# A change to a kernel

A Trainium2 kernel in raw Bass. Each change is traced through the code before it is run; then its result is given, and at the end why.

## The inputs

From the reference program:

~~~python
D_MODEL = 1024
BATCH = 1
SEQ = 512
DEPTH = 2
CONV_CH = D_MODEL // 2
CONV_K = 3
SGU_WIDTH = D_MODEL // 2
SGU_GROUPS = 4
SGU_GROUP_CH = SGU_WIDTH // SGU_GROUPS
CHUNK = 128
ATT_HEADS = 8
HEAD_DIM = 64
ATT_WIDTH = ATT_HEADS * HEAD_DIM
Q_BLOCK = 128
N_BRANCH = 3
D_FF = ((8 * D_MODEL + 3 * 256 - 1) // (3 * 256)) * 256
IN_COLS = 3 * CONV_CH + 2 * SGU_WIDTH + 3 * ATT_WIDTH + N_BRANCH * D_MODEL
EPS = 1e-6
kernel_name = "hybrid_gated_conv_sgu_stickbreaking"
_drawn_inputs = setup_inputs
def setup_inputs(seed: int = 0) -> dict:
    key = jax.random.key(seed)
    ks = jax.random.split(key, 17)
    L, D = DEPTH, D_MODEL
    nrm = lambda k, shape, s: jax.random.normal(k, shape, jnp.float32) * s
    return {
        "x": jax.random.normal(ks[0], (BATCH, SEQ, D), jnp.float32),
        "mix_norm_g": 1.0 + nrm(ks[1], (L, D), 0.02),
        "w_in": nrm(ks[2], (L, D, IN_COLS), D ** -0.5),
        "b_gate": nrm(ks[3], (L, N_BRANCH * D), 0.02),
        "conv_w": nrm(ks[4], (L, CONV_K, CONV_CH), CONV_K ** -0.5),
        "conv_b": nrm(ks[5], (L, CONV_CH), 0.02),
        "sgu_ln_g": 1.0 + nrm(ks[6], (L, SGU_WIDTH), 0.02),
        "sgu_ln_b": nrm(ks[7], (L, SGU_WIDTH), 0.02),
        "sgu_w": nrm(ks[8], (L, SGU_GROUPS, CHUNK, CHUNK), CHUNK ** -0.5),
        "sgu_b": nrm(ks[9], (L, SGU_GROUPS, CHUNK), 0.02),
        "q_norm_g": 1.0 + nrm(ks[10], (L, HEAD_DIM), 0.02),
        "k_norm_g": 1.0 + nrm(ks[11], (L, HEAD_DIM), 0.02),
        "w_branch_out": nrm(ks[12], (L, N_BRANCH, CONV_CH, D), CONV_CH ** -0.5),
        "w_o": nrm(ks[13], (L, D, D), D ** -0.5),
        "ffn_norm_g": 1.0 + nrm(ks[14], (L, D), 0.02),
        "w_gate_up": nrm(ks[15], (L, D, 2 * D_FF), D ** -0.5),
        "w_down": nrm(ks[16], (L, D_FF, D), D_FF ** -0.5),
    }
def setup_inputs(seed=0):
    import zlib
    import numpy as np
    out = dict(_drawn_inputs(seed))
    spreads = {}
    factors = {'b_gate': 7.976,
     'conv_b': 3.722,
     'sgu_ln_g': 8.0,
     'sgu_ln_b': 8.0,
     'sgu_b': 6.004,
     'q_norm_g': 8.0,
     'k_norm_g': 8.0,
     'ffn_norm_g': 2.938}
    for name, (base, spread) in spreads.items():
        noise = np.random.default_rng([zlib.crc32(name.encode()), seed]).standard_normal(out[name].shape)
        drawn = base * np.exp(spread * noise) if base else spread * noise
        out[name] = __import__('jax').numpy.asarray(drawn.astype(out[name].dtype))
    for name, factor in factors.items():
        out[name] = (out[name] * factor).astype(out[name].dtype)
    return out
~~~

## The kernel

This version passes the check below. Parts that the changes do not touch are left out, as marked.

~~~python
from contextlib import ExitStack
import concourse.bass as bass
from concourse import mybir
P = 128
T = 512
NT = T // P
D = 1024
KD = D // P
L = 2
CH = D // 2
KC = CH // P
HD = 64
PAIRS = CH // (2 * HD)
DFF = 2816
KF = DFF // P
PARTS = [(0, 8), (8, 8), (16, 6)]
EPS = 1e-6
MASKED = -1e30
C_B, C_C, C_X, C_U, C_SV, C_Q, C_K, C_V, C_G = [CH * i for i in range(8)] + [8 * CH]
RAW = 4
AHEAD = 3
NK = 2
NB = 4
UP, UA, UM, UO = 10, 8 * 3 + 6, 4 * KD, KD
UF = [2 * n + KD for _, n in PARTS]
B_P, B_A, B_M, B_O = 0, UP, UP + UA, UP + UA + UM
B_F = [B_O + UO, B_O + UO + UF[0], B_O + UO + UF[0] + UF[1]]
UL = B_F[2] + UF[2]
assert UL % RAW == 0
R_GM, R_GF, R_BG, R_CW, R_CB, R_GQ, R_GK, R_G0, NPAR = 0, 8, 16, 40, 52, 56, 57, 58, 66
Z_BLOCKS = [(0, [0]), (1, [1, 3]), (2, [2])]
Z_AT = {0: 0, 1: 0, 3: 384, 2: 0}
S_AT = {0: 0, 1: 512, 3: 896, 2: 1024}
S_COLS = [(0, 512), (512, 512), (1024, 256)]
WARM = 8
M_P, M_PAIR, M_PAIR_LAST = 2, 5, 2
M_SQ, M_SK, M_E0, M_MIX, M_E1 = range(5)
M_LAST_E0, M_LAST_MIX = 0, 1
V_TURN = [2, 3, 0, 1]
M_LAYER = M_P + (PAIRS - 1) * M_PAIR + M_PAIR_LAST + 1
CHAINS = 2 + 2 * PAIRS
F32 = mybir.dt.float32
F32R = mybir.dt.float32r
ALU = mybir.AluOpType
ACT = mybir.ActivationFunctionType
class Units:
    def __init__(self, quad, off=0):
        self.quad, self.off = quad, off
    def count(self, c, credit=0):
        return self.quad * 4 + (self.off + c + 1 + credit)
    def round(self, c, step=1):
        return self.quad * step + ((self.off + c) // 4 + 1) * step
    def slot(self, c):
        return (self.off + c) % 4
def places(l):
    q = UL // 4
    return {
        "P": Units(l * q),
        "A": lambda j: Units(l * q + (B_A // 4) + j * 2, B_A % 4),
        "M": lambda m: Units(l * q + B_M // 4 + m),
        "O": lambda i: Units(l * q + B_O // 4 + i),
        "GU": lambda p, i: Units(l * q + B_F[p] // 4 + i),
        "WD": lambda p, i: Units(l * q + (B_F[p] + 2 * PARTS[p][1]) // 4 + i),
    }
def build(nc, x, params, w_units, sgu_ln_g, sgu_ln_b, sgu_w, sgu_b, out):
    ctx = ExitStack()
    with ctx:
        plan = [(nc.sbuf_base + 31) // 32 * 32]
        def sb(name, shape, dt=F32, at=None):
            size = 4
            for n in shape[1:]:
                size *= n
            if at is None:
                at = plan[0]
                plan[0] += (size + 31) // 32 * 32
            t = nc.alloc_sbuf_tensor_at(name, shape, dt, offset=at)
            offsets[name] = at
            return t
        offsets = {}
        def sem(name):
            return ctx.enter_context(nc.semaphore(name))
# ... lines 82 to 106 left out
        S0 = sb("S0", [P, T])
        S1 = sb("S1", [P, T])
        S2 = sb("S2", [P, T])
        sq_hi = sb("sq_hi", [P, T], F32R)
        sq_lo = sb("sq_lo", [P, T], F32R, at=offsets["S2"])
        QT = sb("QT", [P, T])
        KT = sb("KT", [P, T])
# ... lines 114 to 120 left out
        over = plan[0]
        v_all = sb("v_all", [P, 2 * PAIRS, 2 * T], F32R, at=offsets["ya_hi"] + 4 * T)
        assert over == offsets["ya_hi"] + 32 * T
        q_twice = sb("q_twice", [P, 2, 2 * T], F32R)[:, :, 0:T]
        k_both = sb("k_both", [P, 2, 2 * T], F32R)[:, :, 0:T]
        q_lo = sb("q_lo", [P, 2, T], F32R)
        t_s = sb("t_s", [P, 1280])
        s_hi = sb("s_hi", [P, 1280], F32R)
        s_lo = sb("s_lo", [P, 1280], F32R)
        mid_hi = sb("mid_hi", [P, 8, T], F32R, at=over)
        mid_lo = sb("mid_lo", [P, 8, T], F32R, at=over + 8 * 4 * T)
        plan[0] = max(plan[0], over + 16 * 4 * T)
        conv_in = sb("conv_in", [P, 2 + T])
        N2 = conv_in[:, 2:2 + T]
        sq_sum, sq_one = S2[:, :], N1[:, :]
        eps = sb("eps", [P, 1])
        rt = sb("rt", [P, NT])
        ln_stats = sb("ln_stats", [P, NT, 6])
        ln_mv = sb("ln_mv", [P, NT, 2])
        ln_v = sb("ln_v", [P, NT])
        ln_r = sb("ln_r", [P, NT])
        ln_t = sb("ln_t", [P, NT])
        ln_rstd = sb("ln_rstd", [P, NT])
        par = sb("par", [P, NPAR])
        assert plan[0] <= nc.sbuf_usable_end, plan[0]
        bank = [ctx.enter_context(nc.psum_tensor(f"bank{i}", [P, T], F32)) for i in range(NB)]
        z = [ctx.enter_context(nc.psum_tensor(f"z{i}", [P, T], F32)) for i in range(3)]
        misc = ctx.enter_context(nc.psum_tensor("misc", [P, T], F32))
# ... lines 149 to 167 left out
        par_in = sem("par_in")
# ... lines 169 to 210 left out
        fold_up = sem("fold_up")
        fold_sum = sem("fold_sum")
        fold_hi = sem("fold_hi")
        suf_ok = sem("suf_ok")
        cum_done = sem("cum_done")
        a_exp = sem("a_exp")
        a_hi = sem("a_hi")
        a_lo = sem("a_lo")
        yc_half_ok = sem("yc_half_ok")
        yc_sum = sem("yc_sum")
        yc_hi_ok = sem("yc_hi_ok")
        yc_ok = sem("yc_ok")
        ya_pre = sem("ya_pre")
        ya_hi_ok = sem("ya_hi_ok")
        ya_ok = sem("ya_ok")
        u_raw = sem("u_raw")
        u_ok = sem("u_ok")
        yb_pre = sem("yb_pre")
        yb_hi_ok = sem("yb_hi_ok")
        yb_ok = sem("yb_ok")
        g_raw = sem("g_raw")
        g_sig = sem("g_sig")
        merged = sem("merged")
        yb_bank_free = sem("yb_bank_free")
        silu_in = sem("silu_in")
# ... lines 236 to 242 left out
        def _(sp):
            by_unit = w_units.rearrange("u p n -> p u n")
            def load(at, c, kc=KD):
                sp.wait_ge(unit_done, at.count(c))
                if not isinstance(at.quad, int):
                    sp.sem_inc(passed, 1)
                tile = raw[at.slot(c)][:, 0:kc, :].rearrange("p (a k) n -> p a (k n)", a=1)
                sp.dma_start(tile, by_unit[:, bass.ds(at.quad * 4 + (at.off + c), 1), 0:kc * P]
                             ).then_inc(raw_full[at.slot(c)], 16)
            def load_x(k):
                sp.dma_start(xT[:, k, :], x[:, k, :]).then_inc(x_in[k], 16)
            def load_half(c, half):
                tile = raw[c][:, :, :].rearrange("p k n -> p (k n)")[:, half * T:half * T + T]
                sp.dma_start(tile, first_units[c][:, half, :]).then_inc(raw_full[c] if half else first_in[c], 16)
# ... lines 257 to 265 left out
            for l in range(L):
                pl = places(l)
                for c in range(UP):
                    if l > 0 or c >= RAW:
                        load(pl["P"], c)
                    if l > 0 and c == 3:
                        sp.wait_ge(xg_ok, l * (2 * KD) + KD)
                        sp.dma_start(par[:, :], params[l]).then_inc(par_in, 16)
                    if c == 4:
                        sp.dma_start(ln_g[:, :], sgu_ln_g[l].partition_broadcast(P)).then_inc(ln_in, 16)
# ... lines 276 to 305 left out
        def _(pool):
            def triangle(t, keep, fill, base, mult, step):
                nc.gpsimd.affine_select(out=t, in_=t, compare_op=keep, fill=fill, base=base,
                                        pattern=[[step, P]], channel_multiplier=mult)
# ... lines 310 to 313 left out
            triangle(S2[:, 0:P], ALU.not_equal, 1.0, 0, 1, -1)
            triangle(S0[:, 0:P], ALU.is_ge, 0.0, 0, 1, -1)
            triangle(S1[:, 0:P], ALU.is_gt, MASKED, 0, -1, 1)
            pool.drain()
            pool.sem_inc(ident_ok, 1)
            def add_squares(nth):
                pool.wait_ge(sq_one_ok, (nth + 1) * KD + 2)
                nc.gpsimd.tensor_tensor(sq_sum, N0[:, :], N1[:, :], ALU.add).then_inc(sq_added, 2)
                pool.drain()
                for c in range(2, KD):
                    pool.wait_ge(sq_one_ok, (nth + 1) * KD + c + 1)
                    nc.gpsimd.tensor_tensor(sq_sum, sq_sum, (N0, N1)[c % 2][:, :], ALU.add).then_inc(sq_added, 1)
                    pool.drain()
                nc.gpsimd.tensor_copy(sq_hi[:, :], sq_sum)
                pool.drain()
                nc.gpsimd.tensor_tensor(sq_lo[:, :], sq_sum, sq_hi[:, :].bitcast(F32), ALU.subtract).then_inc(sq_ok, 1)
                pool.drain()
            pool.sem_inc(sq_added, 2)
            pool.wait_ge(consts, 1)
            for l in range(L):
                pool.wait_ge(sw_in, l * 16 + 16)
                pool.sem_inc(passed, 1)
                for g in range(KC):
                    last = nc.gpsimd.affine_select(
                        out=sw_raw[:, g, :], in_=sw_raw[:, g, :], compare_op=ALU.is_ge, fill=0.0,
                        base=0, pattern=[[1, P]], channel_multiplier=-1)
                last.then_inc(sw_masked, 1)
                pool.drain()
                pool.wait_ge(qk_raw, l * 8 + 1)
                for e in range(2):
                    other = slice(HD * (1 - e), HD * (1 - e) + HD)
                    last = nc.gpsimd.memset(q_lo[other, e, :].bitcast(F32), 0.0)
                last.then_inc(q_zero, 1)
                pool.drain()
                for half in range(2 if l + 1 < L else 1):
                    add_squares(l * 2 + half)
        @block.tensor
        def _(pe):
            mm = nc.tensor.matmul
            def unit(at, c, his, los, dsts=None, kc=KD, k0=0, ready=None, between=None):
                wh, wl = w_hi[at.slot(c)], w_lo[at.slot(c)]
                dsts = dsts or [bank[at.slot(c)]]
                per = kc // len(dsts)
                def w_hi_passes(k):
                    if ready:
                        pe.wait_ge(ready[0], ready[1] + (k + 1))
                    dst = dsts[k // per]
                    mm(dst[:, :], wh[:, k0 + k, :], his[k], start=(k % per == 0), stop=False)
                    mm(dst[:, :], wh[:, k0 + k, :], los[k], start=False, stop=False)
                def w_lo_pass(k):
                    return mm(dsts[k // per][:, :], wl[:, k0 + k, :], his[k], start=False, stop=(k % per == per - 1))
                pe.wait_ge(bank_free[at.slot(c)], at.round(c))
                pe.wait_ge(hi_done, at.count(c))
# ... lines 367 to 378 left out
            def token_parts(at, c, u, acc):
                wide = lambda t: t[at.slot(c)][:, :, :].rearrange("p k n -> p (k n)")
                wh, wl = wide(w_hi), wide(w_lo)
                def part(n, kk, x, w, first=False, last=False):
                    k = u * NK + kk
                    return mm(acc[n][:, :], x[:, k, n * P:(n + 1) * P], w[:, kk * T:(kk + 1) * T], start=first, stop=last)
                return wh, wl, part
            def token_unit(at, c, u, acc, turn, frees=None, x_count=None, between=None):
                wh, wl, part = token_parts(at, c, u, acc)
                pe.wait_ge(hi_done, at.count(c))
# ... lines 389 to 418 left out
            def turn(dst, src):
                for n in range(4):
                    last = nc.tensor.transpose(dst[:, n * P:(n + 1) * P], src(n), ident)
                return last
            def factors_turned(l):
                pe.wait_ge(chain_done, l * CHAINS + 2)
                turn(bank_rows, lambda n: rstd[:, n * P:(n + 1) * P]).then_inc(rt_turned, 1)
            def scores(h3, j_pairs, e):
                pe.wait_ge(a_exp, h3 + 3)
                pe.wait_ge(q_ok, j_pairs + 1)
                pe.wait_ge(k_ok, j_pairs + 1)
                for g, blocks in Z_BLOCKS:
                    for n, i in enumerate(blocks):
                        dst = z[g][:, Z_AT[i]:Z_AT[i] + T - P * i]
                        ks, qs = slice(P * i, P * i + P), slice(P * i, T)
                        mm(dst, k_both[:, e, ks], q_twice[:, e, qs], start=(n == 0), stop=False, skip_group_check=True)
                        last = mm(dst, k_both[:, e, ks], q_lo[:, e, qs], start=False, stop=True, skip_group_check=True)
                    last.then_inc(z_done, 1)
# ... lines 437 to 454 left out
                def value(i):
                    return v_all[:, head, i * P:i * P + P]
                def columns(i):
                    return slice(S_AT[i], S_AT[i] + T - P * i)
# ... lines 459 to 465 left out
            def head_squares(n_misc, nth):
                pe.wait_ge(qk_sq, nth)
                pe.wait_ge(misc_free, n_misc + 1)
                mm(misc[:, :], head_ones[:, :], sq_hi[:, :], start=True, stop=False)
                mm(misc[:, :], head_ones[:, :], sq_lo[:, :], start=False, stop=True).then_inc(misc_done, 1)
            def row_squares(nth, dst):
                pe.wait_ge(sq_ok, nth)
                mm(dst[:, :], neg_ones[:, :], sq_hi[:, :], start=True, stop=False)
                mm(dst[:, :], neg_ones[:, :], sq_lo[:, :], start=False, stop=True).then_inc(sq_done, 1)
            def mix(n_misc, j, l):
                pe.wait_ge(sw_ok, l + 1)
                pe.wait_ge(ln_ok, l * NT + NT)
                pe.wait_ge(misc_free, n_misc + 1)
                for n in range(NT):
                    cut = slice(n * P, (n + 1) * P)
                    mm(misc[:, cut], yb_hi[:, j, cut], sw_hi[:, j, :], start=True, stop=False)
                    mm(misc[:, cut], yb_hi[:, j, cut], sw_lo[:, j, :], start=False, stop=False)
                    last = mm(misc[:, cut], yb_lo[:, j, cut], sw_hi[:, j, :], start=False, stop=True)
                last.then_inc(misc_done, 1)
# ... lines 485 to 592 left out
                def gate_up(p, i, first=False):
                    at = pl["GU"](p, i)
                    for c in range(4):
                        unit(at, c, xh, xl, ready=(xg_ok, l * (2 * KD) + KD) if first and c == 0 else None)
                        if first and c == 1:
                            row_squares(l * 2 + 2, bank_sq)
# ... lines 599 to 616 left out
                    def down(i, c):
                        unit(pl["WD"](p, i), c, mh[:n], ml[:n], kc=n, k0=KD - n,
                             ready=(mid_ok, mids + (KD + f0)) if c == 0 else None)
# ... lines 620 to 628 left out
        def _(act):
            af = nc.scalar.activation
            def split_hi(at, c, kc=KD):
                act.wait_ge(raw_full[at.slot(c)], at.round(c, 16))
                af(w_hi[at.slot(c)][:, 0:kc, :], raw[at.slot(c)][:, 0:kc, :], ACT.Copy).then_inc(hi_done, 1)
            def rms_chain(nth, src, count, freed=None):
                act.wait_ge(chain_done, nth + 1)
                op = af(N0[:, :], src[:, :], ACT.Identity, scale=1.0 / count, bias=eps[:, 0:1])
                if freed is not None:
                    op.then_inc(freed, 1)
                act.drain()
                af(N1[:, :], N0[:, :], ACT.Ln)
                act.drain()
                af(N1[:, :], N1[:, :], ACT.Exp, scale=-0.5)
                act.drain()
                af(N2, N1[:, :], ACT.Square).then_inc(chain, 1)
            def xg_round(n_new, c, gain):
                act.wait_ge(x_new, n_new)
                af(xg_hi[:, c, :], xT[:, c, :], ACT.Copy, scale=gain).then_inc(xg_hi_ok, 1)
            def square_one(n_one, c, dst):
                act.wait_ge(sq_added, n_one)
                act.sem_inc(passed, 1)
                af(dst[:, :], xT[:, c, :].rearrange("p a t -> p (a t)"), ACT.Square).then_inc(sq_one_ok, 1)
            def q_round():
                for e in range(2):
                    own = slice(HD * e, HD * e + HD)
                    for rows in (slice(0, HD), slice(HD, P)):
                        last = af(q_twice[rows, e, :], QT[own, :], ACT.Copy)
                last.then_inc(qk_hi, 1)
            def k_round():
                for e in range(2):
                    own = slice(HD * e, HD * e + HD)
                    last = af(k_both[own, e, :], KT[own, :], ACT.Copy)
                last.then_inc(qk_hi, 1)
            def ln_exp_table():
                act.preload_act_table_set("natural_log_exp_and_others")
            def softplus_logs(h3):
                for g, (a, n) in enumerate(S_COLS):
                    act.wait_ge(z_masked, h3 + (g + 1))
                    af(t_s[:, a:a + n], z[g][:, 0:n], ACT.Abs)
                act.drain()
                for g, (a, n) in enumerate(S_COLS):
                    af(t_s[:, a:a + n], t_s[:, a:a + n], ACT.Exp, scale=-1.0)
                act.drain()
                for g, (a, n) in enumerate(S_COLS):
                    af(t_s[:, a:a + n], t_s[:, a:a + n], ACT.Ln, bias=1.0).then_inc(z_ln, 1)
            def softplus_hi(h3):
                for g, (a, n) in enumerate(S_COLS):
                    act.wait_ge(sp_ok, h3 + (g + 1))
                    af(s_hi[:, a:a + n], t_s[:, a:a + n], ACT.Copy).then_inc(sp_hi, 1)
            def fold_halves(h3):
                act.wait_ge(sp_ok, h3 + 3)
                af(fold[0:HD, :], t_s[HD:P, T:1280], ACT.Copy).then_inc(fold_up, 1)
            def fold_round(nth):
                act.wait_ge(fold_sum, nth + 1)
                af(fold_hl[0:HD, :], fold[0:HD, :], ACT.Copy).then_inc(fold_hi, 1)
            def head_square(n_raw, src):
                act.wait_ge(qk_raw, n_raw)
                af(S2[:, :], src[:, :], ACT.Square)
                af(sq_hi[:, :], src[:, :], ACT.Square).then_inc(qk_sq_hi, 1)
            def attention_exp(h3, between=None):
                for g, (a, n) in enumerate(S_COLS):
                    act.wait_ge(cum_done, h3 + (g + 1))
                    af(t_s[:, a:a + n], z[g][:, 0:n], ACT.Exp).then_inc(a_exp, 1)
                if between:
                    between()
                act.drain()
                for g, (a, n) in enumerate(S_COLS):
                    af(s_hi[:, a:a + n], t_s[:, a:a + n], ACT.Copy).then_inc(a_hi, 1)
            def yc_half(n_misc):
                act.wait_ge(misc_done, n_misc + 1)
                af(N1[0:HD, :], misc[HD:P, :], ACT.Copy).then_inc(yc_half_ok, 1)
            def yc_round(nth, j, e):
                rows = slice(HD * e, HD * e + HD)
                act.wait_ge(yc_sum, nth + 1)
                af(yc_hi[rows, bass.ds(j, 1), :].rearrange("p a t -> p (a t)"), N1[rows, :], ACT.Copy).then_inc(yc_hi_ok, 1)
            def ln_round(l, n):
                act.wait_ge(ln_pre, l * NT + n + 1)
                af(yb_hi[:, :, n * P:(n + 1) * P], (S0, S1)[n % 2][:, :].rearrange("p (g c) -> p g c", g=KC),
                   ACT.Copy).then_inc(ln_hi, 1)
            act.dma_start(par[:, :], params[0]).then_inc(par_in, 16)
            ln_exp_table()
            start = Units(0)
            def scaled_x(k):
                act.wait_ge(x_in[k], 16)
                af(xg_hi[:, k, :], xT[:, k, :], ACT.Copy, scale=par[:, R_G0 + k:R_G0 + k + 1]).then_inc(xg_hi_ok, 1)
            def square_x(k):
                af(gates[:, k, :], xT[:, k, :], ACT.Square).then_inc(sq_one_ok, 1)
            def first_split_hi(c, half):
                ks = slice(4 * half, 4 * half + 4)
                act.wait_ge(raw_full[c] if half else first_in[c], 16)
                af(w_hi[c][:, ks, :], raw[c][:, ks, :], ACT.Copy).then_inc(hi_done if half else first_hi, 1)
            act.wait_ge(par_in, 16)
            for k in range(2 * NK):
                scaled_x(k)
# ... lines 724 to 733 left out
            for l in range(L):
# ... lines 735 to 775 left out
                def values_round(turn):
                    n = V_TURN[turn]
                    if turn < NT - 1:
                        act.wait_ge(v_acc_done, l * (NT - 1) + turn + 1)
                    else:
                        act.wait_ge(unit_done, at.count(9, RAW))
                    af(v_all[:, :, n * P:n * P + HD], bank[n][:, :].rearrange("p (h d) -> p h d", d=HD), ACT.Copy,
                       scale=rt[:, n:n + 1]).then_inc(v_hi_ok, 1)
# ... lines 784 to 792 left out
                def pair(j, last, m0):
# ... lines 794 to 797 left out
                    def flat(t):
                        return t[:, bass.ds(j, 1), :].rearrange("p a t -> p (a t)")
                    def ya_round():
                        act.wait_ge(ya_pre, pairs + 1)
                        af(flat(ya_hi), S1[:, :], ACT.Copy).then_inc(ya_hi_ok, 1)
                    def gelu_u():
                        act.wait_ge(u_raw, pairs + 1)
                        af(S2[:, :], S2[:, :], ACT.Gelu).then_inc(u_ok, 1)
                    def yb_round():
                        act.wait_ge(yb_pre, pairs + 1)
                        af(flat(yb_hi), N0[:, :], ACT.Copy).then_inc(yb_hi_ok, 1)
                    if not last:
# ... lines 810 to 813 left out
                    split_hi(at, 4)
                    if last:
                        split_hi(at, 5)
                        attention_exp(h3)
                        split_hi(at, 6)
                        act.wait_ge(a_lo, h3 + 3)
                        softplus_logs(h3 + 3)
                        yc_half(m0 + M_LAST_E0)
                        fold_halves(h3 + 3)
                        softplus_hi(h3 + 3)
                        yc_round(heads, j, 0)
                        split_hi(at, 7)
                        ya_round()
                        fold_round(heads + 1)
                        gelu_u()
                        split_hi(at, 8)
                        yb_round()
                        ln_exp_table()
                        return
                    nch = l * CHAINS + (j * 2 + 3)
                    split_hi(at, 5)
                    def key_squares():
                        act.wait_ge(misc_done, m0 + M_SQ + 1)
                        head_square(heads + 4, KT)
                    attention_exp(h3, key_squares)
                    rms_chain(nch, misc, HD, misc_free)
                    if j == 0:
                        ln_round(l, 3)
# ... lines 842 to 848 left out
                    yc_half(m0 + M_E0)
                    fold_halves(h3 + 3)
                    softplus_hi(h3 + 3)
                    yc_round(heads, j, 0)
                    split_hi(at, 7)
                    fold_round(heads + 1)
                    q_round()
                    split_hi(at, 8)
                    k_round()
                    attention_exp(h3 + 3)
                    split_hi(at, 9)
                    gelu_u()
                    ya_round()
                    split_hi(at, 10)
                    yb_round()
                    ln_exp_table()
                    act.wait_ge(a_lo, h3 + 6)
                    softplus_logs(h3 + 6)
                    yc_half(m0 + M_E1)
                    fold_halves(h3 + 6)
                    yc_round(heads + 1, j, 1)
                    softplus_hi(h3 + 6)
                    fold_round(heads + 2)
                softplus_logs(l * 24)
                fold_halves(l * 24)
                softplus_hi(l * 24)
                fold_round(l * 8)
                for j in range(PAIRS - 1):
                    pair(j, False, m0 + j * M_PAIR)
                m0 = m0 + (PAIRS - 1) * M_PAIR
                pair(PAIRS - 1, True, m0)
                m0 = m0 + M_PAIR_LAST
                act.wait_ge(ya_ok, l * KC + KC)
                act.wait_ge(par_ok, l + 1)
                def merge(m, first):
                    at = pl["M"](m)
                    nm = l * KD + m
                    def sigmoid(s, gate, bias):
                        af(s[:, :], gate, ACT.Sigmoid, bias=par[:, bass.ds(m + (R_BG + bias * KD), 1)]).then_inc(g_sig, 1)
                    split_hi(at, 3, KC)
                    if first:
# ... lines 890 to 904 left out
                    act.wait_ge(merged, nm + 2)
                    af(mid_hi[:, bass.ds(m, 1), :].rearrange("p a t -> p (a t)"), N0[:, :], ACT.Copy).then_inc(mid_hi_ok, 1)
                merge(0, True)
                with act.Fori(1, KD) as m:
# ... lines 909 to 915 left out
                def gate_up(p, i, first=False):
                    at = pl["GU"](p, i)
                    f0 = PARTS[p][0]
                    for c in range(4):
# ... lines 920 to 928 left out
                        if c % 2 == 0:
                            act.wait_ge(silu_in, nf + 1)
                            af(S0[:, :], S0[:, :], ACT.Silu).then_inc(silu_ok, 1)
                        else:
                            act.wait_ge(act_pre, nf + 1)
# ... lines 934 to 955 left out
        def _(dve):
            tt, ts, stt = nc.vector.tensor_tensor, nc.vector.tensor_scalar, nc.vector.scalar_tensor_tensor
            copy = nc.vector.tensor_copy
            def split_lo(at, c, kc=KD):
                dve.wait_ge(hi_done, at.count(c))
                r, h, w = raw[at.slot(c)], w_hi[at.slot(c)], w_lo[at.slot(c)]
                tt(w[:, 0:kc, :], r[:, 0:kc, :], h[:, 0:kc, :].bitcast(F32), ALU.subtract).then_inc(lo_done, 1)
            def scaled(at, c, dst):
                dve.wait_ge(unit_done, at.count(c, RAW))
                return tt(dst, bank[at.slot(c)][:, :], rstd[:, :], ALU.mult).then_inc(bank_free[at.slot(c)], 1)
            def newton(nth, dst):
                dve.wait_ge(chain, nth + 1)
                stt(N2, N0[:, :], -0.5, N2, ALU.mult, ALU.mult)
                dve.drain()
                stt(dst, N2, 1.5, N1[:, :], ALU.add, ALU.mult).then_inc(chain_done, 1)
                dve.drain()
            def causal(h3):
                for g, blocks in Z_BLOCKS:
                    first = [Z_AT[i] // P for i in blocks]
                    dst = z[g][:, :].rearrange("p (b q) -> p b q", q=P)[:, first[0]::(first[-1] - first[0]) or NT, :]
                    dve.wait_ge(z_done, h3 + (g + 1))
                    tt(dst, dst, limit[:, :].rearrange("p (a q) -> p a q", a=1).broadcast_to([P, len(first), P]),
                       ALU.min).then_inc(z_masked, 1)
            def softplus_sum(h3):
                for g, (a, n) in enumerate(S_COLS):
                    dve.wait_ge(z_ln, h3 + (g + 1))
                    stt(t_s[:, a:a + n], z[g][:, 0:n], 0.0, t_s[:, a:a + n], ALU.max, ALU.add).then_inc(sp_ok, 1)
            def softplus_lo(h3):
                for g, (a, n) in enumerate(S_COLS):
                    dve.wait_ge(sp_hi, h3 + (g + 1))
                    tt(s_lo[:, a:a + n], t_s[:, a:a + n], s_hi[:, a:a + n].bitcast(F32), ALU.subtract).then_inc(sp_lo, 1)
            def fold_sums(nth):
                half = slice(0, HD)
                dve.wait_ge(fold_up, nth + 1)
                tt(fold[half, :], fold[half, :], t_s[half, T:1280], ALU.add)
                dve.drain()
                tt(fold[half, 5 * P:], fold[half, 5 * P:], fold[half, 3 * P:4 * P], ALU.add)
                dve.drain()
                tt(fold[half, P:3 * P], fold[half, P:3 * P], fold[half, 4 * P:], ALU.add)
                dve.drain()
                dve.sem_inc(fold_sum, 1)
            def fold_lo(nth):
                half, other = slice(0, HD), slice(HD, P)
                dve.wait_ge(fold_hi, nth + 1)
                tt(fold_hl[other, :], fold[half, :], fold_hl[half, :].bitcast(F32), ALU.subtract).then_inc(suf_ok, 1)
            def square_lo(nth):
                dve.wait_ge(qk_sq_hi, nth + 1)
                tt(sq_lo[:, :], S2[:, :], sq_hi[:, :].bitcast(F32), ALU.subtract).then_inc(qk_sq, 1)
            def attention_lo(h3):
                for g, (a, n) in enumerate(S_COLS):
                    dve.wait_ge(a_hi, h3 + (g + 1))
                    tt(s_lo[:, a:a + n], t_s[:, a:a + n], s_hi[:, a:a + n].bitcast(F32), ALU.subtract).then_inc(a_lo, 1)
            def yc_add(nth, e):
                dve.wait_ge(yc_half_ok, nth + 1)
                tt(N1[HD * e:HD * e + HD, :], N1[0:HD, :], misc[0:HD, :], ALU.add).then_inc(yc_sum, 1)
                dve.drain()
                dve.sem_inc(misc_free, 1)
            def yc_rest(nth, j, e):
                rows = slice(HD * e, HD * e + HD)
                dve.wait_ge(yc_hi_ok, nth + 1)
                flat = lambda t: t[rows, bass.ds(j, 1), :].rearrange("p a t -> p (a t)")
                tt(flat(yc_lo), N1[rows, :], flat(yc_hi).bitcast(F32), ALU.subtract).then_inc(yc_ok, 1)
            def head_norm(nth_chain, s, gain):
                newton(nth_chain, N1[:, :])
                stt(s[:, :], s[:, :], gain, N1[:, :], ALU.mult, ALU.mult).then_inc(qk_nrm, 1)
            def q_rest(n_qk):
                dve.wait_ge(qk_hi, n_qk)
                for e in range(2):
                    own = slice(HD * e, HD * e + HD)
                    last = tt(q_lo[own, e, :], QT[own, :], q_twice[own, e, :].bitcast(F32), ALU.subtract)
                last.then_inc(q_ok, 1)
            def k_rest(n_qk):
                dve.wait_ge(qk_hi, n_qk)
                for e in range(2):
                    own, other = slice(HD * e, HD * e + HD), slice(HD * (1 - e), HD * (1 - e) + HD)
                    last = tt(k_both[other, e, :], KT[own, :], k_both[own, e, :].bitcast(F32), ALU.subtract)
                last.then_inc(k_ok, 1)
# ... lines 1033 to 1044 left out
            dve.wait_ge(ident_ok, 1)
            copy(ident_r[:, :], S2[:, 0:P]).then_inc(ident_in, 1)
            copy(neg_tri[:, :], S0[:, 0:P])
            copy(limit[:, :], S1[:, 0:P])
# ... lines 1049 to 1054 left out
            def rest_of_x(k):
                dve.wait_ge(xg_hi_ok, k + 1)
                stt(xg_lo[:, k, :], xT[:, k, :], par[:, R_G0 + k:R_G0 + k + 1], xg_hi[:, k, :].bitcast(F32),
                    ALU.mult, ALU.subtract).then_inc(xg_ok, 1)
            def first_split_lo(c, half):
                ks = slice(4 * half, 4 * half + 4)
                dve.wait_ge(hi_done if half else first_hi, c + 1)
                tt(w_lo[c][:, ks, :], raw[c][:, ks, :], w_hi[c][:, ks, :].bitcast(F32), ALU.subtract
                   ).then_inc(lo_done if half else first_lo, 1)
            dve.wait_ge(par_in, 16)
            for k in range(2 * NK):
                rest_of_x(k)
# ... lines 1067 to 1072 left out
            def squares_added(dst, a, b, n_squares):
                dve.wait_ge(sq_one_ok, n_squares)
                tt(dst, a, b, ALU.add)
                dve.drain()
# ... lines 1077 to 1085 left out
            for l in range(L):
# ... lines 1087 to 1090 left out
                def layer_norm(n):
                    e = (S0, S1)[n % 2]
                    if n >= 2:
                        dve.drain()
                    stt(e[:, :], v_tok[:, n, :], ln_mv[:, n, 0:1], ln_g[:, :], ALU.subtract, ALU.mult)
                    dve.drain()
                    stt(e[:, :], e[:, :], ln_rstd[:, n:n + 1], ln_b[:, :], ALU.mult, ALU.add).then_inc(ln_pre, 1)
                def layer_norm_lo(n):
                    dve.wait_ge(ln_hi, l * 4 + n + 1)
                    tt(yb_lo[:, :, n * P:(n + 1) * P], (S0, S1)[n % 2][:, :].rearrange("p (g c) -> p g c", g=KC),
                       yb_hi[:, :, n * P:(n + 1) * P].bitcast(F32), ALU.subtract).then_inc(ln_ok, 1)
# ... lines 1102 to 1111 left out
                dve.sem_inc(rt_ok, 1)
                dve.wait_ge(par_in, l * 16 + 16)
                ts(par[:, R_GQ:R_GQ + 1], par[:, R_GQ:R_GQ + 1], HD ** -0.5, None, ALU.mult)
                dve.drain()
# ... lines 1116 to 1149 left out
                def values_rest(turn):
                    n = V_TURN[turn]
                    dve.wait_ge(v_hi_ok, l * NT + turn + 1)
                    stt(v_all[:, :, n * P + HD:(n + 1) * P], bank[n][:, :].rearrange("p (h d) -> p h d", d=HD),
                        rt[:, n:n + 1], v_all[:, :, n * P:n * P + HD].bitcast(F32), ALU.mult, ALU.subtract
                        ).then_inc(bank_free[n], 1)
# ... lines 1156 to 1162 left out
                dve.drain()
                dve.sem_inc(v_ok, 1)
                dve.wait_ge(sw_hi_ok, l + 1)
                tt(sw_lo[:, :, :], sw_raw[:, :, :], sw_hi[:, :, :].bitcast(F32), ALU.subtract).then_inc(sw_ok, 1)
                layer_norm_lo(0)
                layer_norm_lo(1)
                m0 = m0 + M_P
                def pair(j, last, m0):
                    at = pl["A"](j)
                    h3 = l * 24 + j * 6
                    heads = l * 8 + j * 2
                    pairs = l * PAIRS + j
                    j1 = bass.ds(j, 1)
                    def flat(t):
                        return t[:, j1, :].rearrange("p a t -> p (a t)")
                    def tap(k):
                        return par[:, bass.ds(j + (R_CW + 4 * k), 1)]
                    def convolution():
                        dve.drain()
                        tt(conv_in[:, 2:2 + T], S1[:, :], S2[:, :], ALU.mult)
                        dve.drain()
                        ts(S1[:, :], conv_in[:, 2:2 + T], tap(2), par[:, bass.ds(j + R_CB, 1)], ALU.mult, ALU.add)
                        dve.drain()
                        stt(S1[:, :], conv_in[:, 1:1 + T], tap(1), S1[:, :], ALU.mult, ALU.add)
                        dve.drain()
                        stt(S1[:, :], conv_in[:, 0:T], tap(0), S1[:, :], ALU.mult, ALU.add)
                        dve.drain()
                        tt(S1[:, :], S1[:, :], S0[:, :], ALU.mult).then_inc(ya_pre, 1)
                    def ya_rest():
                        dve.wait_ge(ya_hi_ok, pairs + 1)
                        tt(flat(ya_lo), S1[:, :], flat(ya_hi).bitcast(F32), ALU.subtract).then_inc(ya_ok, 1)
                    def yb_rest():
                        dve.wait_ge(yb_hi_ok, pairs + 1)
                        tt(flat(yb_lo), N0[:, :], flat(yb_hi).bitcast(F32), ALU.subtract).then_inc(yb_ok, 1)
                    def yc_before():
                        yc_rest(heads - 1, j - 1, 1)
                    if last:
                        scaled(at, 1, S0[:, :])
                        softplus_lo(h3)
                        fold_lo(heads)
                        yc_before()
                        split_lo(at, 3)
                        split_lo(at, 4)
                        scaled(at, 2, S1[:, :])
                        split_lo(at, 5)
                        attention_lo(h3)
                        scaled(at, 3, S2[:, :])
                        split_lo(at, 6)
                        causal(h3 + 3)
                        convolution()
                        softplus_sum(h3 + 3)
                        yc_add(heads, 0)
                        fold_sums(heads + 1)
                        softplus_lo(h3 + 3)
                        yc_rest(heads, j, 0)
                        scaled(at, 4, S2[:, :])
                        dve.drain()
                        dve.sem_inc(u_raw, 1)
                        split_lo(at, 7)
                        ya_rest()
                        fold_lo(heads + 1)
                        mixed(m0 + M_LAST_MIX, j1)
                        with_u(pairs)
                        split_lo(at, 8)
                        yb_rest()
                        return
                    scaled(at, 1, QT[:, :])
                    dve.drain()
                    dve.sem_inc(qk_raw, 1)
                    if j == 0:
                        scaled(at, 0, gates[:, KC, :])
                        layer_norm(2)
                        square_lo(l * 8 + 2)
                    else:
                        softplus_lo(h3)
                        fold_lo(heads)
                        square_lo(l * 8 + j * 2 + 2)
                        yc_before()
                    split_lo(at, 3)
                    split_lo(at, 4)
                    dve.wait_ge(k_ok, pairs + 1)
                    scaled(at, 2, KT[:, :])
                    dve.drain()
# ... lines 1246 to 1254 left out
                    if j == 0:
                        layer_norm_lo(3)
                    scaled(at, 3, S0[:, :])
                    split_lo(at, 6)
                    causal(h3 + 3)
                    head_norm(nch + 1, KT, par[:, R_GK:R_GK + 1])
                    softplus_sum(h3 + 3)
                    yc_add(heads, 0)
                    fold_sums(heads + 1)
                    scaled(at, 4, S1[:, :])
                    softplus_lo(h3 + 3)
                    yc_rest(heads, j, 0)
                    split_lo(at, 7)
                    fold_lo(heads + 1)
                    q_rest(heads + 3)
                    scaled(at, 5, S2[:, :])
                    split_lo(at, 8)
                    k_rest(heads + 4)
                    convolution()
                    mixed(m0 + M_MIX, j1)
                    split_lo(at, 9)
                    scaled(at, 6, S2[:, :])
                    dve.drain()
                    dve.sem_inc(u_raw, 1)
                    attention_lo(h3 + 3)
                    with_u(pairs)
                    ya_rest()
                    scaled(at, 7, flat(gates))
                    split_lo(at, 10)
                    causal(h3 + 6)
                    yb_rest()
                    scaled(pl["A"](j + 1), 0, gates[:, KC + j + 1, :])
                    softplus_sum(h3 + 6)
                    yc_add(heads + 1, 1)
                    fold_sums(heads + 2)
                def mixed(n_misc, j1):
                    dve.wait_ge(misc_done, n_misc + 1)
                    b = sgu_bias[:, j1, :].broadcast_to([P, NT, P])
                    tt(N0[:, :].rearrange("p (n t) -> p n t", n=NT), misc[:, :].rearrange("p (n t) -> p n t", n=NT),
                       b, ALU.add).then_inc(misc_free, 1)
                def with_u(pairs):
                    dve.drain()
                    dve.wait_ge(u_ok, pairs + 1)
                    tt(N0[:, :], N0[:, :], S2[:, :], ALU.mult).then_inc(yb_pre, 1)
                softplus_sum(l * 24)
                fold_sums(l * 8)
# ... lines 1301 to 1307 left out
                def merge(m, first):
# ... lines 1309 to 1329 left out
                    dve.wait_ge(unit_done, at.count(2, RAW))
                    tt(N0[:, :], bank[at.slot(2)][:, :], S0[:, :], ALU.mult).then_inc(bank_free[at.slot(2)], 1)
                    tt(N1[:, :], bank_yb[:, :], S1[:, :], ALU.mult).then_inc(yb_bank_free, 1)
                    dve.drain()
                    tt(N0[:, :], N0[:, :], N1[:, :], ALU.add)
# ... lines 1335 to 1337 left out
                    dve.wait_ge(unit_done, at.count(3, RAW))
                    tt(N1[:, :], bank[at.slot(3)][:, :], S2[:, :], ALU.mult).then_inc(bank_free[at.slot(3)], 1)
                    dve.drain()
                    tt(N0[:, :], N0[:, :], N1[:, :], ALU.add).then_inc(merged, 1)
# ... lines 1342 to 1346 left out
                with dve.Fori(1, KD) as m:
                    merge(m, False)
                def renew(at, c, i, prep, gain_row=0, news=0, final=False, between=None):
                    dve.wait_ge(unit_done, at.count(c, RAW))
                    xc = bass.ds(i * 4 + c, 1)
# ... lines 1352 to 1371 left out
                def gate_up(p, i, first=False):
                    at = pl["GU"](p, i)
                    f0 = PARTS[p][0]
                    for c in range(4):
# ... lines 1376 to 1386 left out
                        else:
                            scaled(at, c, S1[:, :])
                            dve.drain()
                            dve.wait_ge(silu_ok, nf + 1)
                            tt(N0[:, :], S0[:, :], S1[:, :], ALU.mult).then_inc(act_pre, 1)
                            dve.wait_ge(mid_hi_ok, l * (KD + KF) + (KD + f0) + f + 1)
                            tt(mid_lo[:, f1, :].rearrange("p a t -> p (a t)"), N0[:, :],
# ... lines 1394 to 1424 left out
def kernel(**inputs):
# ... lines 1426 to 1428 left out
    def column(v):
        return np.reshape(v, (-1, P))
    f = {n: np.asarray(v) for n, v in inputs.items()}
    units = []
    def add(w, c0, r0=0, kc=KD):
        block = w[r0 * P:(r0 + kc) * P, c0:c0 + P].reshape(kc, P, P).transpose(1, 0, 2).reshape(P, kc * P)
        units.append(np.pad(block, ((0, 0), (0, (KD - kc) * P))))
    def add_wide(w, c0):
        for k in range(0, KD, NK):
            block = w[k * P:(k + NK) * P, c0:c0 + CH].reshape(NK, P, CH).transpose(1, 0, 2)
            units.append(block.reshape(P, NK * CH))
# ... lines 1440 to 1463 left out
    params = [np.concatenate([column(f["mix_norm_g"][1 - l]), column(f["ffn_norm_g"][l]), column(f["b_gate"][l]),
                              column(f["conv_w"][l]), column(f["conv_b"][l]),
                              column(np.tile(f["q_norm_g"][l], 2)), column(np.tile(f["k_norm_g"][l], 2)),
# ... lines 1467 to 1478 left out
    for name, v in given.items():
        a = np.ascontiguousarray(v)
        arrays[f"in_{name}"] = a
        args.append(nc.dram_tensor(f"in_{name}", a.shape, mybir.dt.from_np(a.dtype), kind="ExternalInput").ap())
    out = nc.dram_tensor("out_x", (P, KD, T), F32, kind="ExternalOutput").ap()
# ... lines 1484 to 1488 left out
~~~

## The check

Each version is built for the chip and then run in the instruction-level simulator with its race detector on. The run must end, and the outputs must be finite and agree with the reference within bounds. A version can fail by a data race, a semaphore race, a deadlock, NaN or inf, wrong values, a read of memory that it has not written, or a refusal by the build. The simulator fills memory that was never written with NaN and refuses most reads of bytes that still belong to an earlier tile.

## Change 1, to the kernel above

~~~diff
--- before.py
+++ after.py
@@ -220,6 +220,8 @@
         yc_sum = sem("yc_sum")
         yc_hi_ok = sem("yc_hi_ok")
         yc_ok = sem("yc_ok")
+        conv_x = sem("conv_x")
+        conv_read = sem("conv_read")
         ya_pre = sem("ya_pre")
         ya_hi_ok = sem("ya_hi_ok")
         ya_ok = sem("ya_ok")
@@ -328,6 +330,20 @@
                 pool.drain()
                 nc.gpsimd.tensor_tensor(sq_lo[:, :], sq_sum, sq_hi[:, :].bitcast(F32), ALU.subtract).then_inc(sq_ok, 1)
                 pool.drain()
+            def convolution(pairs, j):
+                tap = lambda k: par[:, R_CW + 4 * k + j:R_CW + 4 * k + j + 1]
+                pool.wait_ge(conv_x, pairs + 1)
+                nc.gpsimd.tensor_tensor(conv_in[:, 2:2 + T], S1[:, :], S2[:, :], ALU.mult).then_inc(conv_read, 1)
+                pool.drain()
+                nc.gpsimd.tensor_scalar(S1[:, :], conv_in[:, 2:2 + T], tap(2), par[:, R_CB + j:R_CB + j + 1],
+                                        ALU.mult, ALU.add)
+                pool.drain()
+                nc.gpsimd.scalar_tensor_tensor(S1[:, :], conv_in[:, 1:1 + T], tap(1), S1[:, :], ALU.mult, ALU.add)
+                pool.drain()
+                nc.gpsimd.scalar_tensor_tensor(S1[:, :], conv_in[:, 0:T], tap(0), S1[:, :], ALU.mult, ALU.add)
+                pool.drain()
+                nc.gpsimd.tensor_tensor(S1[:, :], S1[:, :], S0[:, :], ALU.mult).then_inc(ya_pre, 1)
+                pool.drain()
             pool.sem_inc(sq_added, 2)
             pool.wait_ge(consts, 1)
             for l in range(L):
@@ -345,6 +361,9 @@
                     last = nc.gpsimd.memset(q_lo[other, e, :].bitcast(F32), 0.0)
                 last.then_inc(q_zero, 1)
                 pool.drain()
+                pool.wait_ge(par_in, l * 16 + 16)
+                for j in range(PAIRS):
+                    convolution(l * PAIRS + j, j)
                 for half in range(2 if l + 1 < L else 1):
                     add_squares(l * 2 + half)
         @block.tensor
@@ -1175,19 +1194,9 @@
                     j1 = bass.ds(j, 1)
                     def flat(t):
                         return t[:, j1, :].rearrange("p a t -> p (a t)")
-                    def tap(k):
-                        return par[:, bass.ds(j + (R_CW + 4 * k), 1)]
                     def convolution():
                         dve.drain()
-                        tt(conv_in[:, 2:2 + T], S1[:, :], S2[:, :], ALU.mult)
-                        dve.drain()
-                        ts(S1[:, :], conv_in[:, 2:2 + T], tap(2), par[:, bass.ds(j + R_CB, 1)], ALU.mult, ALU.add)
-                        dve.drain()
-                        stt(S1[:, :], conv_in[:, 1:1 + T], tap(1), S1[:, :], ALU.mult, ALU.add)
-                        dve.drain()
-                        stt(S1[:, :], conv_in[:, 0:T], tap(0), S1[:, :], ALU.mult, ALU.add)
-                        dve.drain()
-                        tt(S1[:, :], S1[:, :], S0[:, :], ALU.mult).then_inc(ya_pre, 1)
+                        dve.sem_inc(conv_x, 1)
                     def ya_rest():
                         dve.wait_ge(ya_hi_ok, pairs + 1)
                         tt(flat(ya_lo), S1[:, :], flat(ya_hi).bitcast(F32), ALU.subtract).then_inc(ya_ok, 1)
@@ -1207,14 +1216,15 @@
                         split_lo(at, 5)
                         attention_lo(h3)
                         scaled(at, 3, S2[:, :])
+                        convolution()
                         split_lo(at, 6)
                         causal(h3 + 3)
-                        convolution()
                         softplus_sum(h3 + 3)
                         yc_add(heads, 0)
                         fold_sums(heads + 1)
                         softplus_lo(h3 + 3)
                         yc_rest(heads, j, 0)
+                        dve.wait_ge(conv_read, pairs + 1)
                         scaled(at, 4, S2[:, :])
                         dve.drain()
                         dve.sem_inc(u_raw, 1)
@@ -1269,10 +1279,11 @@
                     q_rest(heads + 3)
                     scaled(at, 5, S2[:, :])
                     split_lo(at, 8)
+                    convolution()
                     k_rest(heads + 4)
-                    convolution()
                     mixed(m0 + M_MIX, j1)
                     split_lo(at, 9)
+                    dve.wait_ge(conv_read, pairs + 1)
                     scaled(at, 6, S2[:, :])
                     dve.drain()
                     dve.sem_inc(u_raw, 1)
~~~

### Trace

**Step 1. The hunks.**
- Hunk 1 adds semaphores `conv_x` and `conv_read`.
- Hunk 2 adds a Pool `convolution(pairs, j)`. It reads S0, S1, S2 and `par`, writes `conv_in[:, 2:514]` and S1, and increments `conv_read` and `ya_pre`.
- Hunk 3 has Pool wait `par_in` and run PAIRS = 4 convolutions per layer, between the `q_zero` work and `add_squares`.
- Hunk 4 reduces the DVE `convolution` to a drain plus `sem_inc(conv_x, 1)`.
- Hunk 5 (last pair) moves the call to directly after `scaled(at, 3, S2)` and adds a `conv_read` wait before `scaled(at, 4, S2)`.
- Hunk 6 (other pairs) moves the call before `k_rest` and adds a `conv_read` wait before `scaled(at, 6, S2)`.

**Step 2. Semaphore values.** `pairs = l * 4 + j` on both engines. Pair 0 has one `conv_x` increment, and Pool waits for 1. Pair 3 has the fourth, and Pool waits for 4. Layer 1 starts at 5 and ends at 8. `conv_read` and `ya_pre` each gain one per convolution, so DVE waits `conv_read` for 1 to 8 and ACT waits `ya_pre` for the same values. Each of these three counters has one incrementing engine in the printed lines. Can DVE increment `conv_x` for pair 1 before Pool has passed its wait for pair 0? DVE first waits `conv_read` at 1, which comes from an instruction behind that wait. The counts are exact and ordered.

**Step 3. Inputs ready for Pool.** In a non-last pair, `scaled(at, 3, S0[:, :])`, `scaled(at, 4, S1[:, :])` and `scaled(at, 5, S2[:, :])` all stand before the new call. In the last pair `scaled(at, 1, S0)`, `scaled(at, 2, S1)` and `scaled(at, 3, S2)` do. The function keeps `dve.drain()` before `dve.sem_inc(conv_x, 1)`. The Trainium skill's PSUM page states that an increment on a trailing sequencer instruction is no completion signal, but that a drain waits for the engine to go fully idle. The drain comes first here, so the three writes have landed.

**Step 4. S2 overwritten too early?** Only the first Pool instruction, `tensor_tensor(conv_in[:, 2:2 + T], S1, S2, MULT)`, reads S2, and its completion increments `conv_read`. Both later DVE writes of S2 wait for that. ACT `gelu_u` writes S2 after `u_raw`, itself behind the DVE write. ACT `head_square` also writes S2. The printed key square is in `attention_exp(h3, key_squares)`, ahead of `split_hi(at, 7)`; its `qk_sq_hi` result is consumed by `square_lo`. Some of the DVE lines between (1246 to 1254) are left out, but those squares feed the chain whose `head_norm(nch + 1, ...)` precedes S2's reload. The next pair's query square follows its own `qk_raw`. No S2 access is left unordered.

**Step 5. S1 and S0 in flight.** Pool rewrites S1 three times and then multiplies by S0. ACT `ya_round` reads S1 after `ya_pre`, and DVE `ya_rest` reads it after `ya_hi_ok`. Does any DVE line between the call and `ya_rest` touch S0 or S1? In a non-last pair the lines are `k_rest` (KT, k_both), `mixed` (misc, N0), `split_lo`, S2, `attention_lo` and `with_u` (N0, S2). In the last pair they are `split_lo`, `causal`, `softplus_sum`, `yc_add` (N1), `fold_sums`, `softplus_lo`, `yc_rest` and S2. None names S0 or S1. The next pair's writes follow `ya_rest`, so they follow the final Pool product.

**Step 6. The alias N2.** `N2 = conv_in[:, 2:2 + T]`, which ACT `rms_chain` and DVE `newton` use. Before the convolution, `head_norm(nch + 1, KT, ...)` runs `newton`, whose final read is drained ahead of `conv_x`. After it, the next `rms_chain` on ACT lies behind `ya_round` and its `ya_pre` wait. Last pair: its printed ACT branch runs to `return` with no `rms_chain`. Thus the alias is protected on both sides. Columns 0:2 are initialised in lines not printed; any such DVE setup precedes the drain in hunk 4, and other writers cannot be judged.

**Step 7. `fold`, whose placement is left out.** In the last pair `fold_halves(h3 + 3)` may now overlap the Pool work, since it waits only for `sp_ok`. Could `fold` share S0 or S1? In a non-last pair S0 is loaded before `softplus_sum(h3 + 3)` and used after `fold_sums`, so sharing would already destroy S0. S1 is loaded between `fold_sums(heads + 1)` and `fold_lo(heads + 1)`, so sharing it would destroy `fold`. Its 768 columns also exceed `conv_in`'s 514. The overlap looks harmless, although the allocation itself is unseen.

**Step 8. `par`.** Pool waits `par_in` at 16, then 32, and reads columns R_CW and R_CB. DVE only rescales R_GQ in the printed lines, another column. Can the second DMA increment `par_in`, or overwrite `par`, before Pool finishes layer 0? SP waits `xg_ok` at `l * 16 + 8` for l = 1, so 24: layer 0 supplies the last of those after merge, and ACT enters merge behind `ya_ok`, which follows the convolutions. Both the wait and the reads are ordered ahead.

The columns match: `R_CW + 4 * k + j` equals the old `bass.ds(j + (R_CW + 4 * k), 1)`, and at j = 3, k = 2 it is 51, below R_CB = 40 + 12 = 52.

**Step 9. Deadlock on Pool.** Pool reaches convolution 0 after `qk_raw` at `l * 8 + 1` and `q_zero`. Does a pair need later Pool work? `add_squares` uses squares of the new x, after merge or the FFN. Next-layer `sw_raw` masking comes after them. In a non-last pair ACT runs `gelu_u` first; it needs `u_raw`, which needs `conv_read`, which needs only `conv_x`. In the last pair `ya_round` runs first and depends on Pool alone. No cycle appears.

**Step 10. Pool's own chain.** Every dependent step has `pool.drain()` between. Each core also works on the same partitions throughout. `sq_sum` writes S2 only after `sq_one_ok` from later x squares, following the final pair.

**Step 11. Operand legality.** All operands are fp32 in SBUF, all starting at partition 0, with [P, 1] scalars. `tensor_tensor` is already used on Pool. `tensor_scalar` and `scalar_tensor_tensor` are new there; the Trainium skill does not say that Pool refuses or accepts them. This stays open as a risk of build refusal. Arithmetic order matches the removed code, so values should agree. Two semaphores are added; the total with unprinted arrays cannot be formed.

**Step 12. Weighing.** No printed line gives a race, cycle or changed value. The riskiest access is Pool's use of `conv_in` under its alias N2, closed by ACT's `act.wait_ge(ya_pre, pairs + 1)` ahead of the next chain. The remaining doubt is the build accepting the two new Pool forms. The forecast is a pass.

Verdict before the run: it passes the check (chance of passing: 72 in 100).

### Result

The version was refused by the build.

~~~text
ValueError: I-1100: Engine Pool is invalid for TensorScalarPtr instruction. Must be DVE. A scalar_tensor_tensor runs only on the Vector engine (DVE), and the compiler refuses the program. Use nc.vector.scalar_tensor_tensor
  line 1495, in kernel: build(nc, *args, out)
  line 307, in build: @block.gpsimd
  line 366, in _: convolution(l * PAIRS + j, j)
  line 341, in convolution: nc.gpsimd.scalar_tensor_tensor(S1[:, :], conv_in[:, 1:1 + T], tap(1), S1[:, :], ALU.mult, ALU.add)
~~~

## Trying a fix

Step 11 found this risk: it left open whether the build accepts `scalar_tensor_tensor` on Pool. The message refuses it at line 341, the `tap(1)` call, as a TensorScalarPtr instruction that must be on DVE. The `tap(0)` call has the same slip. Each needs a separate multiply and add, with scratch.

~~~diff
--- before.py
+++ after.py
@@ -334,12 +334,16 @@
                 tap = lambda k: par[:, R_CW + 4 * k + j:R_CW + 4 * k + j + 1]
                 pool.wait_ge(conv_x, pairs + 1)
-                nc.gpsimd.tensor_tensor(conv_in[:, 2:2 + T], S1[:, :], S2[:, :], ALU.mult).then_inc(conv_read, 1)
+                nc.gpsimd.tensor_tensor(conv_in[:, 2:2 + T], S1[:, :], S2[:, :], ALU.mult)
                 pool.drain()
                 nc.gpsimd.tensor_scalar(S1[:, :], conv_in[:, 2:2 + T], tap(2), par[:, R_CB + j:R_CB + j + 1],
                                         ALU.mult, ALU.add)
                 pool.drain()
-                nc.gpsimd.scalar_tensor_tensor(S1[:, :], conv_in[:, 1:1 + T], tap(1), S1[:, :], ALU.mult, ALU.add)
+                nc.gpsimd.tensor_scalar(S2[:, :], conv_in[:, 1:1 + T], tap(1), None, ALU.mult)
                 pool.drain()
-                nc.gpsimd.scalar_tensor_tensor(S1[:, :], conv_in[:, 0:T], tap(0), S1[:, :], ALU.mult, ALU.add)
+                nc.gpsimd.tensor_tensor(S1[:, :], S1[:, :], S2[:, :], ALU.add)
+                pool.drain()
+                nc.gpsimd.tensor_scalar(S2[:, :], conv_in[:, 0:T], tap(0), None, ALU.mult)
+                pool.drain()
+                nc.gpsimd.tensor_tensor(S1[:, :], S1[:, :], S2[:, :], ALU.add).then_inc(conv_read, 1)
                 pool.drain()
                 nc.gpsimd.tensor_tensor(S1[:, :], S1[:, :], S0[:, :], ALU.mult).then_inc(ya_pre, 1)
~~~

Both refused calls become `tensor_scalar` and `tensor_tensor`; the build had already passed a Pool `tensor_scalar` before line 341. S2 is free as scratch after the product, and moving `conv_read` to the last add keeps DVE's next S2 write behind every scratch access. Drains order each reuse. The counts stay one per convolution, and no space is added. A hidden S2 or `conv_in` access in left-out lines, or a later refusal of the pointer scalars, remains the smaller risk. Chance of passing: 82 in 100.

The patched version passed the check.

The run confirms that the build accepts the `tensor_scalar` and `tensor_tensor` forms on Pool and that the check passes; it was not run on a chip. The patch cures the fault for the check and keeps the convolution on Pool. With S2 as scratch, `conv_read` comes only after the last add, so DVE's reload of S2 is ordered after more Pool instructions than before; a separate scratch buffer would keep the early release. That no left-out line touches S2 meanwhile was assumed.

## Why change 1 failed

The deciding rule comes from the message: a `scalar_tensor_tensor` runs only on the Vector engine, and the compiler refuses the program that places it on Pool. Before the change the same arithmetic was `stt(...)`, bound to `nc.vector.scalar_tensor_tensor`, which met the rule. The move to Pool removed that protection.

On a chip. The build refuses this version, so no program exists and nothing reaches a chip.

The trace in hindsight. Step 12's forecast went wrong. Step 11 rightly named `scalar_tensor_tensor` as new on Pool and left its legality open "as a risk of build refusal", but step 12 still forecast a pass. The printed kernel gave a warning: the fused form appears only through DVE's `stt`, while every Pool compute call printed before the change is `affine_select`, `memset`, `tensor_copy` or `tensor_tensor`. That is a sign, not proof. Step 11 also grouped `tensor_scalar` with it, yet that call stands earlier, drew no message, and remains in the patched version, which passed.

Step 8's wording "ACT enters merge behind `ya_ok`" holds by `act.wait_ge(ya_ok, l * KC + KC)`. Step 4 rests on `head_norm(nch + 1, ...)` preceding the reload of S2, which is right for `scaled(at, 5, S2[:, :])`. Its statement that only the first Pool instruction reads S2 describes the version before the patch; in the patched version S2 is also scratch, and `conv_read` covers those accesses. The trace named no definite second fault, and the run showed none.

To carry over. When arithmetic moves from the Vector engine to Pool, check each instruction form for its engine; `scalar_tensor_tensor` is refused on Pool, while a `tensor_scalar` multiply followed by a `tensor_tensor` add was accepted here.
